# A change to a kernel

A Trainium2 kernel in raw Bass for eight cores. Each change is traced through the code before it is run; then its result is given, and at the end why.

## The reference

~~~python
import jax, jax.numpy as jnp
from jax import lax
import numpy as np
D_MODEL = 1024
BATCH = 16
SEQ = 2048
DEPTH = 2
N_MIXERS = 2
N_HGRN_LAYERS = (DEPTH + N_MIXERS - 1) // N_MIXERS
N_CONV_LAYERS = DEPTH // N_MIXERS
MEM_LEN = 256
HGRN_HEADS = 8
HGRN_DIM = D_MODEL // HGRN_HEADS
HGRN_CHUNK = 64
CONV_WIDTH = 31
XATTN_HEADS = 4
XATTN_DIM = D_MODEL // XATTN_HEADS
D_FF = 2816
RMS_EPS = 1e-6
LN_EPS = 1e-5
kernel_name = "hgrn2_conformer_conv_interleaved_macaron_memxattn"
def rms_norm(x, g):
    xf = x.astype(jnp.float32)
    y = xf * lax.rsqrt(jnp.mean(xf * xf, axis=-1, keepdims=True) + RMS_EPS)
    return (y * g.astype(jnp.float32)).astype(x.dtype)
def layer_norm(x, g, b):
    xf = x.astype(jnp.float32)
    mu = jnp.mean(xf, axis=-1, keepdims=True)
    var = jnp.mean(jnp.square(xf - mu), axis=-1, keepdims=True)
    y = (xf - mu) * lax.rsqrt(var + LN_EPS)
    return (y * g.astype(jnp.float32) + b.astype(jnp.float32)).astype(x.dtype)
def swiglu_ffn(h, w_in, w_out):
    gate, up = jnp.split(h @ w_in, 2, axis=-1)
    return (jax.nn.silu(gate) * up) @ w_out
def hgrn2_mixer(h, w_in, head_norm, w_out, lb):
    B, S, D = h.shape
    n_chunks = S // HGRN_CHUNK
    f32 = jnp.float32
    q, f, i, g = jnp.split(h @ w_in, 4, axis=-1)
    q = jax.nn.silu(q.astype(f32))
    ff = f.astype(f32)
    lbf = lb.astype(f32)
    log_forget = jnp.log(lbf + (1.0 - lbf) * jax.nn.sigmoid(ff))
    k = (1.0 - lbf) * jax.nn.sigmoid(-ff)
    v = i.astype(f32)
    def to_chunks(t):
        return t.reshape(B, n_chunks, HGRN_CHUNK, HGRN_HEADS, HGRN_DIM).transpose(1, 0, 3, 2, 4)
    causal = jnp.tril(jnp.ones((HGRN_CHUNK, HGRN_CHUNK), dtype=bool))
    def chunk_step(state, inp):
        qb, kb, vb, gb = inp
        G = jnp.cumsum(gb, axis=2)
        o_inter = jnp.einsum('bhtk,bhkv->bhtv', qb * jnp.exp(G), state)
        diff = G[:, :, :, None, :] - G[:, :, None, :, :]
        decay = jnp.exp(jnp.where(causal[None, None, :, :, None], diff, -jnp.inf))
        scores = jnp.einsum('bhtk,bhsk,bhtsk->bhts', qb, kb, decay)
        o_intra = jnp.einsum('bhts,bhsv->bhtv', scores, vb)
        G_last = G[:, :, -1:, :]
        k_dec = kb * jnp.exp(G_last - G)
        new_state = state * jnp.exp(G_last[:, :, 0, :, None]) + jnp.einsum('bhsk,bhsv->bhkv', k_dec, vb)
        return new_state, o_inter + o_intra
    state0 = jnp.zeros((B, HGRN_HEADS, HGRN_DIM, HGRN_DIM), f32)
    _, o = lax.scan(chunk_step, state0, (to_chunks(q), to_chunks(k), to_chunks(v), to_chunks(log_forget)))
    o = o.transpose(1, 0, 3, 2, 4).reshape(B, S, HGRN_HEADS, HGRN_DIM).astype(h.dtype)
    o = rms_norm(o, head_norm.reshape(HGRN_HEADS, HGRN_DIM)).reshape(B, S, D)
    o = o * jax.nn.silu(g)
    return o @ w_out
def conformer_conv_mixer(h, w_in, b_in, dw, dw_b, ln_g, ln_b, w_out, b_out):
    D = h.shape[-1]
    a, gate = jnp.split(h @ w_in + b_in, 2, axis=-1)
    u = a * jax.nn.sigmoid(gate)
    u = lax.conv_general_dilated(
        u, dw.astype(u.dtype)[:, None, :], window_strides=(1,),
        padding=[(CONV_WIDTH - 1, 0)],
        dimension_numbers=('NWC', 'WIO', 'NWC'), feature_group_count=D) + dw_b
    u = jax.nn.silu(layer_norm(u, ln_g, ln_b))
    return u @ w_out + b_out
def memory_cross_attention(h, mem_n, wq, wkv, wo):
    B, S, D = h.shape
    q = (h @ wq).reshape(B, S, XATTN_HEADS, XATTN_DIM)
    k, v = jnp.split(mem_n @ wkv, 2, axis=-1)
    k = k.reshape(B, MEM_LEN, XATTN_HEADS, XATTN_DIM)
    v = v.reshape(B, MEM_LEN, XATTN_HEADS, XATTN_DIM)
    s = jnp.einsum('bshd,bmhd->bhsm', q, k).astype(jnp.float32) * (XATTN_DIM ** -0.5)
    p = jax.nn.softmax(s, axis=-1).astype(v.dtype)
    o = jnp.einsum('bhsm,bmhd->bshd', p, v).reshape(B, S, D)
    return o @ wo
def setup_inputs(seed: int = 0) -> dict:
    key = jax.random.key(seed)
    ks = iter(jax.random.split(key, 40))
    D, F, L = D_MODEL, D_FF, DEPTH
    nA, nB = N_HGRN_LAYERS, N_CONV_LAYERS
    def w(shape, fan_in):
        return jax.random.normal(next(ks), shape, jnp.float32) * (fan_in ** -0.5)
    def gain(shape):
        return 1.0 + 0.02 * jax.random.normal(next(ks), shape, jnp.float32)
    def bias(shape):
        return 0.02 * jax.random.normal(next(ks), shape, jnp.float32)
    return {
        "x": jax.random.normal(next(ks), (BATCH, SEQ, D), jnp.float32),
        "mem": jax.random.normal(next(ks), (BATCH, MEM_LEN, D), jnp.float32),
        "ffn1_norm": gain((L, D)),
        "ffn1_w_in": w((L, D, 2 * F), D),
        "ffn1_w_out": w((L, F, D), F),
        "mix_norm": gain((L, D)),
        "hgrn_w_in": w((nA, D, 4 * D), D),
        "hgrn_head_norm": gain((nA, D)),
        "hgrn_w_out": w((nA, D, D), D),
        "hgrn_lb_logits": 0.1 * jax.random.normal(next(ks), (nA + 1, D), jnp.float32),
        "conv_w_in": w((nB, D, 2 * D), D),
        "conv_b_in": bias((nB, 2 * D)),
        "conv_dw": w((nB, CONV_WIDTH, D), CONV_WIDTH),
        "conv_dw_b": bias((nB, D)),
        "conv_ln_g": gain((nB, D)),
        "conv_ln_b": bias((nB, D)),
        "conv_w_out": w((nB, D, D), D),
        "conv_b_out": bias((nB, D)),
        "xattn_norm": gain((L, D)),
        "xattn_wq": w((L, D, D), D),
        "xattn_wkv": w((L, D, 2 * D), D),
        "xattn_wo": w((L, D, D), D),
        "ffn2_norm": gain((L, D)),
        "ffn2_w_in": w((L, D, 2 * F), D),
        "ffn2_w_out": w((L, F, D), F),
        "mem_norm": gain((D,)),
        "final_norm": gain((D,)),
    }
def reference(x, mem, ffn1_norm, ffn1_w_in, ffn1_w_out, mix_norm,
              hgrn_w_in, hgrn_head_norm, hgrn_w_out, hgrn_lb_logits,
              conv_w_in, conv_b_in, conv_dw, conv_dw_b, conv_ln_g, conv_ln_b, conv_w_out, conv_b_out,
              xattn_norm, xattn_wq, xattn_wkv, xattn_wo,
              ffn2_norm, ffn2_w_in, ffn2_w_out, mem_norm, final_norm):
    mem_n = rms_norm(mem, mem_norm)
    lower_bounds = jnp.cumsum(jax.nn.softmax(hgrn_lb_logits.astype(jnp.float32), axis=0), axis=0)
    h = x
    for layer in range(DEPTH):
        h = h + 0.5 * swiglu_ffn(rms_norm(h, ffn1_norm[layer]), ffn1_w_in[layer], ffn1_w_out[layer])
        hn = rms_norm(h, mix_norm[layer])
        j = layer // N_MIXERS
        if layer % N_MIXERS == 0:
            mixed = hgrn2_mixer(hn, hgrn_w_in[j], hgrn_head_norm[j], hgrn_w_out[j], lower_bounds[j])
        else:
            mixed = conformer_conv_mixer(hn, conv_w_in[j], conv_b_in[j], conv_dw[j], conv_dw_b[j],
                                         conv_ln_g[j], conv_ln_b[j], conv_w_out[j], conv_b_out[j])
        h = h + mixed.astype(h.dtype)
        h = h + memory_cross_attention(rms_norm(h, xattn_norm[layer]), mem_n,
                                       xattn_wq[layer], xattn_wkv[layer], xattn_wo[layer])
        h = h + 0.5 * swiglu_ffn(rms_norm(h, ffn2_norm[layer]), ffn2_w_in[layer], ffn2_w_out[layer])
    return rms_norm(h, final_norm)
~~~

## The kernel

This version passes the check below. Parts that the changes do not touch are left out, as marked.

~~~python
import numpy as np
import concourse.bass as bass
import concourse.mybir as mybir
from concourse.bass_utils import run_bass_kernel_spmd
F32 = mybir.dt.float32
BF16 = mybir.dt.bfloat16
AF = mybir.ActivationFunctionType
ALU = mybir.AluOpType
D = 1024
KC = 8
FF = 2816
FC = 22
MEM = 256
CW = 31
PAD = 32
N_CORES = 8
RMS_EPS = 1e-6
LN_EPS = 1e-5
PG = 256
SILU = "silu_and_others"
LNEXP = "natural_log_exp_and_others"
SIGM = "sigmoid_and_others"
ENGS = ("pe", "act", "dve", "pool", "sp")
class Bank:
    __slots__ = ("vid", "i", "n", "lo")
    def __init__(self, vid, n, lo):
        self.vid = vid
        self.i = None
        self.n = n
        self.lo = lo
class Prog:
    XLAT = 195.0
    OVERLAP = 95.0
    PE_LAT = 260.0
    DMA_LAT = 1600.0
    DMA_BW = 285.0
    NBANK = 8
    MAX_HOLD = 4
    TBL_COST = 1300.0
    TBL_AGE = 6000.0
    TBL_LOOK = 1300.0
    def __init__(self):
        self.ops = []
        self.last_w = {}
        self.readers = {}
        self.nbank = 0
        self.bank_ops = {}
    def bank(self, n=1, lo=0):
        b = Bank(self.nbank, n, lo)
        self.nbank += 1
        return b
    def op(self, eng, fn, reads=(), writes=(), dma=False, d=None, nbytes=0, tbl=None, part=False, after=(), brk=False, chain=None):
        idx = len(self.ops)
        deps = set(after)
        bank = None
        for k in reads:
            w = self.last_w.get(k)
            if w is not None:
                deps.add(w)
            if k[0] == "ps":
                bank = k[1]
                self.bank_ops.setdefault(bank, []).append(idx)
        for k in writes:
            w = self.last_w.get(k)
            if w is not None:
                deps.add(w)
            deps.update(self.readers.get(k, ()))
            if k[0] == "ps":
                bank = k[1]
                self.bank_ops.setdefault(bank, []).append(idx)
        deps.discard(idx)
        if d is None:
            d = {"pe": 216.0, "act": 597.0, "dve": 690.0, "pool": 1270.0, "sp": 60.0}[eng]
            if dma and eng == "pool":
                d = 550.0
        if eng == "act" or eng == "dve":
            d -= self.OVERLAP
        self.ops.append(dict(eng=eng, fn=fn, deps=deps, dma=dma, signal=False, d=d, bank=bank, nbytes=nbytes, tbl=tbl, part=part, brk=brk, chain=chain))
        for k in reads:
            self.readers.setdefault(k, set()).add(idx)
        for k in writes:
            self.last_w[k] = idx
            self.readers[k] = set()
        return idx
# ... lines 85 to 271 left out
    def emit(self, sems, dma_sems):
# ... lines 273 to 327 left out
        def semobj(s):
            return dma_sems[s[1]] if s[0] == "dma" else sems[s[1]]
# ... lines 330 to 362 left out
        return run
class ABuf:
    def __init__(self, arena, off_bytes, n, dtype):
        esz = 4 if dtype == F32 else 2
        assert off_bytes % 4 == 0
        nb = n * esz
        assert nb % 4 == 0
        self.off = off_bytes
        self.esz = esz
        self.n = n
        a = arena[:, off_bytes // 4:(off_bytes + nb) // 4]
        self.ap = a if dtype == F32 else a.bitcast(BF16)
        assert tuple(self.ap.shape) == (128, n), (self.ap.shape, n)
    def keys(self, lo=0, hi=None):
        hi = self.n if hi is None else hi
        b0 = self.off + lo * self.esz
        b1 = self.off + hi * self.esz
        return [("pg", i) for i in range(b0 // PG, (b1 - 1) // PG + 1)]
class Carver:
    def __init__(self, arena, nbytes):
        self.arena = arena
        self.nbytes = nbytes
        self.off = 0
    base = 0
    def reset(self):
        self.off = self.base
    def take(self, n, dtype):
        esz = 4 if dtype == F32 else 2
        nb = (n * esz + PG - 1) // PG * PG
        assert self.off + nb <= self.nbytes, ("arena overflow", self.off, nb, self.nbytes)
        b = ABuf(self.arena, self.off, n, dtype)
        self.off += nb
        return b
def build(T=2048, NSEQ=2, stages=None, dump=None):
    NT = T // 128
    NB = T // 512
    ALL = ["ffn1_0", "mix_0", "xattn_0", "ffn2_0", "ffn1_1", "mix_1", "xattn_1", "ffn2_1", "final"]
    stages = ALL if stages is None else stages
    nc = bass.Bass("TRN2", target_bir_lowering=False)
    def din(name, shape):
        return nc.dram_tensor(name, list(shape), F32, kind="ExternalInput").ap()
    x_d = din("x", [NSEQ, T, D])
    mem_d = din("mem", [NSEQ, MEM, D])
    ffn_norm_d = [din("ffn1_norm", [2, D]), din("ffn2_norm", [2, D])]
    ffn_win_d = [din("ffn1_w_in", [2, FC, 128, 2048]), din("ffn2_w_in", [2, FC, 128, 2048])]
    ffn_wout_d = [din("ffn1_w_out", [2, FC, 128, D]), din("ffn2_w_out", [2, FC, 128, D])]
    mix_norm_d = din("mix_norm", [2, D])
    hg_win_d = din("hgrn_w_in", [KC, 128, 4 * KC * 128])
    vec_d = din("vecs_in", [128, 64])
    hg_wout_d = din("hgrn_w_out", [1, D, D])
    cv_win_d = din("conv_w_in", [KC, 128, 2 * KC * 128])
    cv_tp_d = din("conv_tp", [4 * KC, 128, 8 * 2 * 128])
    cv_wout_d = din("conv_w_out", [2, 128, KC * 512])
    cv_bout_d = din("conv_b_out", [1, D])
    xa_norm_d = din("xattn_norm", [2, D])
    xa_wq_d = din("xattn_wq", [2, 2, 128, KC * 512])
    xa_wkv_d = din("xattn_wkv", [2, 4, 128, KC * 512])
    xa_wo_d = din("xattn_wo", [2, 2, 128, KC * 512])
    mem_norm_d = din("mem_norm", [D])
    fin_norm_d = din("final_norm", [D])
    y_d = nc.dram_tensor("y", [NSEQ, T, D], F32, kind="ExternalOutput").ap()
    dbg_d = nc.dram_tensor("dbg", [128, 8, 512], F32, kind="ExternalOutput").ap() if dump is not None else None
    HNT_B = KC * T * 2
    ARENA_B = HNT_B + 92 * 1024
    from contextlib import ExitStack
    es = ExitStack()
    with es:
        def sb(name, shape, dt):
            return es.enter_context(nc.sbuf_tensor(name, list(shape), dt))
        h = sb("h", [128, NT, D], F32)
        arena = sb("arena", [128, ARENA_B // 4], F32)
        gB = sb("gB", [128, 2, D], F32)
        hn_tok = sb("hn_tok", [128, 2, D], BF16)
        junk = sb("junk", [128, D], BF16)
# ... lines 437 to 445 left out
        ps = es.enter_context(nc.psum_tensor("ps", [128, 8, 512], F32))
        sems = {e: es.enter_context(nc.semaphore("s_" + e)) for e in ENGS}
        dma_sems = [es.enter_context(nc.semaphore("dq%d" % i)) for i in range(24)]
        block = es.enter_context(nc.Block())
        P = Prog()
        CV = Carver(arena, ARENA_B)
        CV.base = HNT_B
        hnT_buf = ABuf(arena, 0, KC * T, BF16)
        hnT = hnT_buf.ap.rearrange("p (c t) -> p c t", t=T)
        identf_b = ABuf(arena, ARENA_B - 16384, 128, F32)
        onesf_b = ABuf(arena, ARENA_B - 16384 + 512, 128, F32)
        identf, onesf = identf_b.ap, onesf_b.ap
        memt_buf = ABuf(arena, HNT_B + 57344 if T == 2048 else ARENA_B - 8192, 2 * D, F32)
        memt = memt_buf.ap.rearrange("p (t d) -> p t d", d=D)
        V_L0, V_L1, V_HN, V_BA, V_BG, V_DWB, V_LNG, V_LNB, V_LB, V_NHO, V_MID, V_LHO = range(12)
        def psk(b):
            return [("ps", b)]
        def psb(b):
            return ps[:, b.i, :]
        def psb16(b):
            return ps[:, b.i, :].bitcast(BF16)
        def load_x_tile(sq, tt, after=()):
            return P.op("sp", lambda e: e.dma_start(out=h[:, tt, :], in_=x_d[sq, tt * 128:(tt + 1) * 128, :]), writes=[("h", tt)], dma=True, nbytes=1 << 19, after=after)
        P.op("pool", lambda e: e.memset(identf[:], 0.0), writes=identf_b.keys(), d=280)
        P.op("pool", lambda e: e.affine_select(out=identf[:], in_=identf[:], pattern=[[-1, 128]], compare_op=ALU.not_equal, fill=1.0, base=0, channel_multiplier=1), reads=identf_b.keys(), writes=identf_b.keys(), d=280)
        P.op("pool", lambda e: e.tensor_copy(out=ident[:], in_=identf[:]), reads=identf_b.keys(), writes=["ident"], d=280)
        P.op("pool", lambda e: e.memset(onesf[:], 1.0), writes=onesf_b.keys(), d=280)
        P.op("pool", lambda e: e.tensor_copy(out=ones[:], in_=onesf[:]), reads=onesf_b.keys(), writes=["ones"], d=280)
        P.op("pool", lambda e: e.affine_select(out=onesf[:], in_=onesf[:], pattern=[[1, 128]], compare_op=ALU.is_ge, fill=0.0, base=0, channel_multiplier=-1), reads=onesf_b.keys(), writes=onesf_b.keys(), d=280)
        P.op("pool", lambda e: e.tensor_copy(out=maskT[:], in_=onesf[:]), reads=onesf_b.keys(), writes=["maskT"], d=280)
        P.op("pool", lambda e: e.memset(avg32[:], 1.0 / 32), writes=["avg32"], d=200)
        P.op("pool", lambda e: e.memset(mhalf[:], -0.5), writes=["mhalf"], d=100)
        def load_gain(slot, src, after=()):
            P.op("sp", lambda e: e.dma_start(out=gB[:, slot, :], in_=src.partition_broadcast(128)), writes=[("gB", slot)], dma=True, nbytes=1 << 19, after=after)
        gslot = [0]
        early = stages and stages[0] == "ffn1_0"
# ... lines 482 to 487 left out
        def norm_stats(src_tile_ap, col, rkeys):
            P.op("act", lambda e: e.activation(out=junk[:], in_=src_tile_ap, func=AF.Square, accum_out=stat[:, 0, col:col + 1]), reads=rkeys, writes=[("ss", col)], d=1235, chain="junk")
        def rstd_of(c0, n, key):
            P.op("pool", lambda e: e.tensor_scalar(out=stat[:, 1, c0:c0 + n], in0=stat[:, 0, c0:c0 + n], scalar1=1.0 / D, scalar2=RMS_EPS, op0=ALU.mult, op1=ALU.add), reads=[("ss", c) for c in range(c0, c0 + n)], writes=[("sd", key)], d=280)
            P.op("pool", lambda e: e.tensor_tensor(out=stat[:, 2, c0:c0 + n], in0=stat[:, 1, c0:c0 + n], in1=mhalf[:, 0:n], op=ALU.pow), reads=[("sd", key), "mhalf"], writes=[("rstd", key)], d=640)
        def begin_norm(gain_src, after=()):
            g = gslot[0] % 2
            gslot[0] += 1
            load_gain(g, gain_src, after)
            return g
        def tile_rstd(tt):
            norm_stats(h[:, tt, :], tt, [("h", tt)])
            rstd_of(tt, 1, tt)
        def block_rstd(blk):
            for tt in range(blk * 4, blk * 4 + 4):
                tile_rstd(tt)
        def norm_block(blk, g, skip_rstd=False):
            if not skip_rstd:
                block_rstd(blk)
# ... lines 507 to 521 left out
        def final_block(blk, g, sq_i):
            for tt in range(blk * 4, blk * 4 + 4):
# ... lines 524 to 528 left out
                if sq_i + 1 < NSEQ:
                    load_x_tile(sq_i + 1, tt)
        def hnT_keys(blk):
            if blk not in hk_cache:
                hk_cache[blk] = [k for c in range(KC) for k in hnT_buf.keys(c * T + blk * 512, c * T + (blk + 1) * 512)]
            return hk_cache[blk]
        hk_cache = {}
        def wload(dst_ap, src_ap, wkeys, after=()):
            return P.op("pool", lambda e: e.dma_start(out=dst_ap, in_=src_ap), writes=wkeys, dma=True, nbytes=int(np.prod(dst_ap.shape)) * 4, after=after)
        def add_to_h(tt, half, b):
            P.op("dve", lambda e: e.tensor_tensor(out=h[:, tt, half * 512:(half + 1) * 512], in0=psb(b), in1=h[:, tt, half * 512:(half + 1) * 512], op=ALU.add),
                 reads=psk(b) + [("h", tt)], writes=[("h", tt)])
        SUPERS = [4, 4, 2, 4, 4, 4]
        class Ffn:
            def __init__(self, which, layer, ends=(False, False)):
                CV.reset()
                order = [(k, p) for k in range(len(SUPERS)) for p in range(NB // 2)]
# ... lines 546 to 573 left out
            def load(self, after=()):
                c = self.loaded
                if c >= len(self.seq):
                    return None
                self.loaded += 1
                u = self.wu[c % 4]
                return wload(u.ap[:, 0:2048], self.win[self.seq[c]], u.keys(0, 2048), after)
            def load_out(self, after=()):
                c = self.oloaded
                if c >= len(self.seq):
                    return None
                self.oloaded += 1
                return wload(self.wo[c % 4].ap, self.wout[self.seq[c]], self.wo[c % 4].keys(), after)
            def mix(self):
# ... lines 588 to 592 left out
                def q(i):
                    return u.ap[:, i * 512:(i + 1) * 512], u.keys(i * 512, (i + 1) * 512)
                for o, i0, i1, op in ((4, 3, 2, ALU.add), (5, 4, 0, ALU.subtract), (3, 0, 3, ALU.subtract), (6, 1, 5, ALU.subtract)):
                    P.op("dve", lambda e, o=o, i0=i0, i1=i1, op=op: e.tensor_tensor(out=q(o)[0], in0=q(i0)[0], in1=q(i1)[0], op=op), reads=q(i0)[1] + q(i1)[1], writes=q(o)[1], d=425)
        def x_half(kh, blk):
            return hnT[:, kh * 4:(kh + 1) * 4, blk * 512:(blk + 1) * 512], [k for c in range(kh * 4, kh * 4 + 4) for k in hnT_buf.keys(c * T + blk * 512, c * T + (blk + 1) * 512)]
        def mix_x(F, p):
            t0, t1 = 2 * p, 2 * p + 1
            tb = [(b.ap.rearrange("p (k n) -> p k n", n=512), b.keys()) for b in F.tb[p]]
            b11, b12, b21, b22 = x_half(0, t0), x_half(0, t1), x_half(1, t0), x_half(1, t1)
            for o, i0, i1 in ((tb[0], b12, b11), (b12, b22, b12), (tb[1], b22, tb[0]), (tb[2], b21, tb[1])):
                P.op("dve", lambda e, o=o, i0=i0, i1=i1: e.tensor_tensor(out=o[0], in0=i0[0], in1=i1[0], op=ALU.subtract), reads=i0[1] + i1[1], writes=o[1], d=1200)
        def emit_ffn(which, layer, hook, F=None):
            F = F or Ffn(which, layer, (which == 0 and layer == 0, which == 1 and layer == 1))
# ... lines 607 to 609 left out
            final_of = {p: g for g, (p, members, rel) in enumerate(F.groups)}
            def blk_mm(bank, ui, slot, x, start):
                u = F.wu[ui]
                for k in range(4):
                    P.op("pe", lambda e, bank=bank, k=k: e.matmul(psb(bank), lhsT=u.ap[:, slot * 512 + k * 128:slot * 512 + (k + 1) * 128], rhs=x[0][:, k, :], start=(start and k == 0), stop=(k == 3), skip_group_check=not start),
                         reads=u.keys(slot * 512, (slot + 1) * 512) + x[1], writes=psk(bank), brk=(k == 0))
            def snap(bank, s):
                P.op("act", lambda e: e.activation(out=s.ap, in_=psb(bank), func=AF.Copy), reads=psk(bank), writes=s.keys())
            def add(bank, s, o):
                P.op("dve", lambda e: e.tensor_tensor(out=o.ap, in0=psb(bank), in1=s.ap, op=ALU.add), reads=psk(bank) + s.keys(), writes=o.keys())
            def silu(s, o):
                P.op("act", lambda e: e.activation(out=o.ap, in_=s.ap, func=AF.Silu), reads=s.keys(), writes=o.keys(), tbl=SILU, d=640)
# ... lines 622 to 636 left out
            SLOT = {1: 0, 2: 1, 3: 6, 4: 2, 5: 4, 6: 5, 7: 3}
            def prod(q, n, bank, start):
                blk_mm(bank, q.u, SLOT[n], q.x[n], start)
            def period(q, m):
# ... lines 641 to 656 left out
                if m:
                    prod(m, 4, m.A, False)
                    P.op("dve", lambda e: e.tensor_tensor(out=m.act.ap[:, 0:512], in0=psb(m.A), in1=m.sg[0].ap, op=ALU.mult), reads=psk(m.A) + m.sg[0].keys(), writes=m.act.keys(0, 512))
                    prod(m, 3, m.E, False)
                    add(m.E, m.snap[1], m.snap[1])
                    silu(m.snap[1], m.sg[1])
                    P.op("dve", lambda e: e.tensor_tensor(out=m.act.ap[:, 512:1024], in0=m.up.ap, in1=m.sg[1].ap, op=ALU.mult), reads=m.up.keys() + m.sg[1].keys(), writes=m.act.keys(512, 1024), d=425)
            def outtile(grp, t8, half):
# ... lines 665 to 668 left out
                for j, (c, act) in enumerate(members):
                    wo = F.wo[c % 4]
                    P.op("pe", lambda e, j=j, wo=wo, act=act: e.matmul(psb(bo), lhsT=act.ap[:, t8 * 128:(t8 + 1) * 128], rhs=wo.ap[:, half * 512:(half + 1) * 512], start=(j == 0), stop=(j == n - 1)),
                         reads=act.keys(t8 * 128, (t8 + 1) * 128) + wo.keys(half * 512, (half + 1) * 512), writes=psk(bo))
                P.op("dve", lambda e: e.scalar_tensor_tensor(out=h[:, tt, half * 512:(half + 1) * 512], in0=psb(bo), scalar=0.5, in1=h[:, tt, half * 512:(half + 1) * 512], op0=ALU.mult, op1=ALU.add),
                     reads=psk(bo) + [("h", tt)], writes=[("h", tt)])
            todo = []
# ... lines 676 to 685 left out
            def load_super():
                nxt = [members for p, members, rel in F.groups if members[0] == F.oloaded]
                for _ in (nxt[0] if nxt else ()):
                    F.load_out()
            def drain(k):
                for _ in range(min(k, len(todo))):
                    todo.pop(0)()
# ... lines 693 to 699 left out
            for i in range(len(sets) + 1):
                q = make(i) if i < len(sets) else None
                if q is not None and q.p not in mixed_x:
                    mixed_x.add(q.p)
                    mix_x(F, q.p)
                period(q, old)
# ... lines 706 to 711 left out
                drain(8)
                if old is not None:
                    members.append((old.c, old.act))
                    if old.c == F.groups[old.g][1][-1]:
                        drain(len(todo))
                        assert F.oloaded > old.c
                        queue_out((old.p, members), old.g)
                        members = []
                old = q
            drain(len(todo))
        def emit_xattn(layer, hook):
            wq_d = xa_wq_d[layer]
            wkv_d = xa_wkv_d[layer]
            wo_d = xa_wo_d[layer]
            CV.reset()
            wkv = [CV.take(KC * 512, BF16) for _ in range(2)]
            wo = CV.take(KC * D, BF16)
            oT = CV.take(KC * 512, BF16)
            wq = CV.take(KC * D, BF16)
            kT = CV.take(KC * MEM, BF16)
            vsb = CV.take(2 * D, BF16)
            qT = CV.take(KC * 512, BF16)
            expT = [CV.take(2 * 512, BF16) for _ in range(2)]
            rB = [CV.take(512, F32) for _ in range(2)]
            wqv = wq.ap.rearrange("p (f k n) -> p f k n", f=2, n=512)
            wov = wo.ap.rearrange("p (f k n) -> p f k n", f=2, n=512)
            kTv = kT.ap.rearrange("p (c m) -> p c m", m=MEM)
            vv = vsb.ap.rearrange("p (t n) -> p t n", n=D)
            qTv = qT.ap.rearrange("p (c n) -> p c n", n=512)
            oTv = oT.ap.rearrange("p (c n) -> p c n", n=512)
            def load_kvblk(i):
                wload(wkv[i % 2].ap.rearrange("p (k n) -> p k n", n=512), wkv_d[i].rearrange("p (k n) -> p k n", n=512), wkv[i % 2].keys())
            load_kvblk(0)
            load_kvblk(1)
            for hf in range(2):
                wload(wqv[:, hf], wq_d[hf].rearrange("p (k n) -> p k n", n=512), wq.keys(hf * KC * 512, (hf + 1) * KC * 512))
            for i in range(4):
                wv = wkv[i % 2].ap.rearrange("p (k n) -> p k n", n=512)
                if i < 2:
                    for c4 in range(4):
                        b = P.bank()
                        for k in range(KC):
                            P.op("pe", lambda e, b=b, k=k, c4=c4, wv=wv: e.matmul(ps[:, b.i, 0:MEM], lhsT=wv[:, k, c4 * 128:(c4 + 1) * 128], rhs=memnT[:, k, :], start=(k == 0), stop=(k == KC - 1)),
                                 reads=wkv[i % 2].keys() + ["memnT"], writes=psk(b), d=110)
                        P.op("act", lambda e, b=b, c=i * 4 + c4: e.activation(out=kTv[:, c, :], in_=ps[:, b.i, 0:MEM], func=AF.Copy, scale=float(256 ** -0.5)), reads=psk(b), writes=kT.keys())
                else:
                    for mt in range(2):
                        b = P.bank()
                        for k in range(KC):
                            P.op("pe", lambda e, b=b, k=k, mt=mt, wv=wv: e.matmul(psb(b), lhsT=memnT[:, k, mt * 128:(mt + 1) * 128], rhs=wv[:, k, :], start=(k == 0), stop=(k == KC - 1)),
                                 reads=wkv[i % 2].keys() + ["memnT"], writes=psk(b))
                        P.op("dve", lambda e, b=b, mt=mt, i=i: e.tensor_copy(out=vv[:, mt, (i - 2) * 512:(i - 1) * 512], in_=psb(b)), reads=psk(b), writes=vsb.keys())
                if i + 2 < 4:
                    load_kvblk(i + 2)
            for hf in range(2):
                wload(wov[:, hf], wo_d[hf].rearrange("p (k n) -> p k n", n=512), wo.keys(hf * KC * 512, (hf + 1) * KC * 512))
            xi = [0]
            def qproj(blk):
                for c in range(KC):
                    b = P.bank()
                    for k in range(KC):
                        P.op("pe", lambda e, b=b, k=k, c=c: e.matmul(psb(b), lhsT=wqv[:, c // 4, k, (c % 4) * 128:(c % 4 + 1) * 128], rhs=hnT[:, k, blk * 512:(blk + 1) * 512], start=(k == 0), stop=(k == KC - 1)),
                             reads=wq.keys() + hnT_keys(blk), writes=psk(b))
                    if c % 2 == 0:
                        P.op("act", lambda e, b=b, c=c: e.activation(out=qTv[:, c, :], in_=psb(b), func=AF.Copy), reads=psk(b), writes=qT.keys(c * 512, (c + 1) * 512))
                    else:
                        P.op("dve", lambda e, b=b, c=c: e.tensor_copy(out=qTv[:, c, :], in_=psb(b)), reads=psk(b), writes=qT.keys(c * 512, (c + 1) * 512))
            def woproj(blk):
                for t4 in range(4):
                    tt = blk * 4 + t4
                    for half in range(2):
                        b = P.bank()
                        for c in range(KC):
                            P.op("pe", lambda e, b=b, c=c, t4=t4, half=half: e.matmul(psb(b), lhsT=oTv[:, c, t4 * 128:(t4 + 1) * 128], rhs=wov[:, half, c, :], start=(c == 0), stop=(c == KC - 1)),
                                 reads=oT.keys() + wo.keys(), writes=psk(b))
                        add_to_h(tt, half, b)
            pend_hook = [None]
            qproj(0)
            for blk in range(NB):
                def scores(hh, xs):
                    ev = expT[xs].ap.rearrange("p (t n) -> p t n", n=512)
                    for mt in range(2):
                        b = P.bank()
                        for j in range(2):
                            c = 2 * hh + j
                            P.op("pe", lambda e, b=b, j=j, c=c, mt=mt: e.matmul(psb(b), lhsT=kTv[:, c, mt * 128:(mt + 1) * 128], rhs=qTv[:, c, :], start=(j == 0), stop=(j == 1)),
                                 reads=kT.keys() + qT.keys(c * 512, (c + 1) * 512), writes=psk(b))
                        P.op("act", lambda e, b=b, mt=mt, ev=ev: e.activation(out=ev[:, mt, :], in_=psb(b), func=AF.Exp), reads=psk(b), writes=expT[xs].keys(mt * 512, (mt + 1) * 512), tbl=LNEXP)
                def attend(hh, xs):
                    ev = expT[xs].ap.rearrange("p (t n) -> p t n", n=512)
                    bd = P.bank()
                    for mt in range(2):
                        P.op("pe", lambda e, bd=bd, mt=mt, ev=ev: e.matmul(psb(bd), lhsT=ones[:], rhs=ev[:, mt, :], start=(mt == 0), stop=(mt == 1)),
                             reads=expT[xs].keys() + ["ones"], writes=psk(bd))
                    P.op("act", lambda e, bd=bd, xs=xs: e.activation(out=rB[xs].ap, in_=psb(bd), func=AF.Ln), reads=psk(bd), writes=rB[xs].keys(), tbl=LNEXP)
                    P.op("act", lambda e, xs=xs: e.activation(out=rB[xs].ap, in_=rB[xs].ap, func=AF.Exp, scale=-1.0), reads=rB[xs].keys(), writes=rB[xs].keys(), tbl=LNEXP)
                    for j in range(2):
                        c = 2 * hh + j
                        b = P.bank()
                        for mt in range(2):
                            P.op("pe", lambda e, b=b, c=c, mt=mt, ev=ev: e.matmul(psb(b), lhsT=vv[:, mt, c * 128:(c + 1) * 128], rhs=ev[:, mt, :], start=(mt == 0), stop=(mt == 1)),
                                 reads=vsb.keys() + expT[xs].keys(), writes=psk(b))
                        P.op("dve", lambda e, b=b, c=c, xs=xs: e.tensor_tensor(out=oTv[:, c, :], in0=psb(b), in1=rB[xs].ap, op=ALU.mult), reads=psk(b) + rB[xs].keys(), writes=oT.keys(c * 512, (c + 1) * 512))
                scores(0, 0)
                for hh in range(4):
                    if hh + 1 < 4:
                        scores(hh + 1, (hh + 1) % 2)
                    attend(hh, hh % 2)
                if blk + 1 < NB:
                    qproj(blk + 1)
                if pend_hook[0] is not None:
                    hook(pend_hook[0])
                    pend_hook[0] = None
                woproj(blk)
                if hasattr(hook, "pre"):
                    hook.pre(blk)
                pend_hook[0] = blk
            hook(pend_hook[0])
        def emit_conv(hook):
            NBK = T // 32
            RL = NBK + 2
            HB = NB // 2
            NEX = 4
            UPB = 4224
            EX = HNT_B
            SB = EX + 12288
            WI = EX + 20480
            US = WI + 8192
            UP = US + 3072
            U2 = HNT_B + 40960
            assert UP + 2 * UPB <= U2
            U6 = U2 + 6 * NB * 2048
            assert U6 + 4096 <= ARENA_B
            def at(pos, n, dt):
                return ABuf(arena, pos, n, dt)
            uP = [at(UP + i * UPB, 32 * RL, BF16) for i in range(2)]
            ex = [at(EX + i, 8 * 2 * 128, BF16) for i in (0, 4096, 16384, 8192)]
# ... lines 849 to 851 left out
            wout = [[at(p, 4 * 512, BF16) for p in pp] for pp in ((EX + 16384, UP), (WI + 4096,))]
            hF = ABuf(arena, 0, KC * T // 2, F32)
            hFv = hF.ap.rearrange("p (c t) -> p c t", t=T // 2)
            def hv(r, blk):
                return hFv[:, r:r + 2, blk * 256:(blk + 1) * 256], [k for q in (r, r + 1) for k in hF.keys(q * T // 2 + blk * 256, q * T // 2 + (blk + 1) * 256)]
            def pair(ap):
                return ap.rearrange("p (a n) -> p a n", n=256)
            def in_hn(c, blk):
                return c == 7 or (c == 6 and blk < HB)
            def u2f(c, blk):
                return at(U2 + (blk * 6 + c) * 2048 if c < 6 else U6 + (blk - HB) * 2048, 512, F32)
            def u2v(c, blk):
                if in_hn(c, blk):
                    return hv(2 * (7 - c), blk)
                q = u2f(c, blk)
                return pair(q.ap), q.keys()
            def yv(c, blk):
                if in_hn(c, blk):
                    r = 2 * (7 - c)
                    return hnT[:, r, blk * 512:(blk + 1) * 512], hnT_buf.keys(r * T + blk * 512, r * T + (blk + 1) * 512)
                q = u2f(c, blk)
                return q.ap.bitcast(BF16)[:, 0:512], q.keys(0, 256)
            def lnbuf(r, hf):
                lo = hf * 512 if T // 2 > 512 else 0
                return hFv[:, r, lo:lo + 512], hF.keys(r * T // 2 + lo, r * T // 2 + lo + 512)
            g = gslot[0] % 2
# ... lines 878 to 881 left out
            def bout_add(tt):
                P.op("pool", lambda e: e.tensor_tensor(out=h[:, tt, :], in0=h[:, tt, :], in1=gB[:, g, :], op=ALU.add), reads=[("h", tt), ("gB", g)], writes=[("h", tt)], d=2360)
            def load_wi(c):
                wload(wi[c % 2].ap, cv_win_d[c], wi[c % 2].keys())
            def exq(c, qd):
                if c < KC - 1:
                    return ex[qd].ap, ex[qd].keys()
                if qd == 0:
                    return gB[:, g, :].bitcast(BF16), [("gB", g)]
                q = wi[0] if qd == 1 else ex[qd - 2]
                return q.ap, q.keys()
            def load_ex(c, qd):
                ap, k = exq(c, qd)
                wload(ap, cv_tp_d[4 * c + qd], k)
# ... lines 896 to 939 left out
                def src():
                    return ps[:, b.i:b.i + 4, :].rearrange("p a n -> p (a n)")[:, 0:32 * NBK].rearrange("p (j b) -> p b j", b=NBK)
# ... lines 942 to 959 left out
            ALLB = list(range(NB))
            HALF = [ALLB[:HB], ALLB[HB:]]
            def pre(c):
                if 0 < c < KC - 1:
                    load_wi(c + 1)
                for tt in range(min(3 * c * NT // 16, NT), min(3 * (c + 1) * NT // 16, NT)):
                    bout_add(tt)
            def ln(hf):
                r0, r1 = 32 * HALF[hf][0], 32 * (HALF[hf][-1] + 1)
                (m, mk), (v, vk) = lnbuf(6, hf), lnbuf(7, hf)
                P.op("act", lambda e: e.activation(out=m[r0:r1, :], in_=ps[r0:r1, bs.i, :], func=AF.Copy, scale=1.0 / D), reads=psk(bs), writes=mk)
                P.op("dve", lambda e: e.tensor_tensor(out=v[r0:r1, :], in0=m[r0:r1, :], in1=m[r0:r1, :], op=ALU.mult), reads=mk, writes=vk, d=600)
                P.op("dve", lambda e: e.scalar_tensor_tensor(out=v[r0:r1, :], in0=ps[r0:r1, bq.i, :], scalar=1.0 / D, in1=v[r0:r1, :], op0=ALU.mult, op1=ALU.subtract), reads=psk(bq) + vk, writes=vk)
                P.op("act", lambda e: e.activation(out=v[r0:r1, :], in_=v[r0:r1, :], func=AF.Ln, bias=LN_EPS), reads=vk, writes=vk, tbl=LNEXP)
                P.op("act", lambda e: e.activation(out=v[r0:r1, :], in_=v[r0:r1, :], func=AF.Exp, scale=-0.5), reads=vk, writes=vk, tbl=LNEXP)
# ... lines 975 to 1003 left out
            def load_wout(half, q):
                wload(woutv[half][q][0], cv_wout_d[half][:, q * 2048:(q + 1) * 2048], woutv[half][q][1])
# ... lines 1006 to 1032 left out
        def emit_hgrn(hook, mid=None):
            CV.reset()
            HG = 4
# ... lines 1036 to 1038 left out
            SQ, TH, LF, G = [[CV.take(512, F32) for _ in range(2)] for _ in range(4)]
# ... lines 1040 to 1047 left out
            def load_head(hd):
                s = hd % 2
                v = wi[s].ap.rearrange("p (a k n) -> p a k n", a=4, n=128)
                for a in (1, 0, 3, 2):
                    wload(v[:, a], hg_win_d[hd][:, a * KC * 128:(a + 1) * KC * 128].rearrange("p (k n) -> p k n", n=128), wi[s].keys(a * KC * 128, (a + 1) * KC * 128))
            def load_wo(hd):
                wload(wo[hd % HG].ap, hg_wout_d[0][hd * 128:(hd + 1) * 128, :], wo[hd % HG].keys())
            def ch(buf):
                return buf.ap.rearrange("p (t n) -> p t n", n=128)
# ... lines 1057 to 1060 left out
                def grp(a):
                    bb = P.bank()
                    for k in range(KC):
                        P.op("pe", lambda e, bb=bb, a=a, k=k: e.matmul(psb(bb), lhsT=v[:, a, k, :], rhs=hnT[:, k, blk * 512:(blk + 1) * 512], start=(k == 0), stop=(k == KC - 1)),
                             reads=wi[s].keys(a * KC * 128, (a + 1) * KC * 128) + hnT_keys(blk), writes=psk(bb))
                    return bb
# ... lines 1067 to 1191 left out
        for sq_i in range(NSEQ):
# ... lines 1193 to 1206 left out
            def store_block(blk, sq_i=sq_i):
                for tt in range(blk * 4, blk * 4 + 4):
                    P.op("sp", lambda e, tt=tt: e.dma_start(out=y_d[sq_i, tt * 128:(tt + 1) * 128, :], in_=h[:, tt, :]), reads=[("h", tt)], writes=[("y", sq_i, tt)], dma=True)
                    if sq_i + 1 < NSEQ:
                        load_x_tile(sq_i + 1, tt)
            def tail_hook_factory(sq_i=sq_i):
                if has_final:
                    gf = begin_norm(fin_norm_d)
                    return lambda blk: final_block(blk, gf, sq_i)
                return store_block
            if not seq_stages:
                hk = tail_hook_factory()
                for blk in range(NB):
                    hk(blk)
            else:
                g0 = g_first if early and sq_i == 0 else begin_norm(seq_stages[0][0])
                for blk in range(NB):
                    norm_block(blk, g0)
                for i, (gsrc, emit_fn) in enumerate(seq_stages):
                    if i + 1 < len(seq_stages):
                        gn = begin_norm(seq_stages[i + 1][0], (x_at[-1],) if sq_i == 0 and i == 0 else ())
                        pre_done = set()
                        def hk(blk, gn=gn, pre_done=pre_done):
                            norm_block(blk, gn, skip_rstd=(blk in pre_done))
                        def hk_pre(blk, pre_done=pre_done):
                            block_rstd(blk)
                            pre_done.add(blk)
                        hk.pre = hk_pre
                    else:
# ... lines 1236 to 1239 left out
        def _(e):
            run("sp", e)
        @block.scalar
        def _(e):
            run("act", e)
        @block.vector
        def _(e):
            run("dve", e)
        @block.gpsimd
        def _(e):
            run("pool", e)
        @block.tensor
        def _(e):
            run("pe", e)
        build.stats = P.stats
    return nc
_PASS = ["mem", "ffn1_norm", "ffn2_norm", "mix_norm", "hgrn_w_out", "conv_b_out", "xattn_norm", "mem_norm", "final_norm"]
def conv_toeplitz(dw):
    pad = np.concatenate([dw, np.zeros((1, D), dw.dtype)], axis=0)
    s = np.arange(32)[:, None]
    t = np.arange(32)[None, :]
    tap = np.stack([CW - 1 - (t - s), CW - 1 - (t + 32 - s)])
    tap = np.where((tap >= 0) & (tap < CW), tap, CW)
    w = pad[tap]
    w = w.reshape(2, 32, 32, KC, 4, 4, 8).transpose(3, 5, 4, 1, 6, 0, 2)
    e = np.zeros((KC, 4, 4, 32, 8, 2, 4, 32), dw.dtype)
    for q in range(4):
        e[:, :, q, :, :, :, q, :] = w[:, :, q]
    return e.reshape(4 * KC, 128, 8 * 2 * 128)
def host_inputs(inputs):
    a = {k: np.ascontiguousarray(np.asarray(inputs[k], dtype=np.float32)) for k in ["x"] + _PASS}
    w = np.asarray(inputs["conv_w_in"], dtype=np.float32)[0].reshape(KC, 128, 2, KC, 128)
    a["conv_w_in"] = np.ascontiguousarray(w.transpose(3, 1, 2, 0, 4)).reshape(KC, 128, 2 * KC * 128)
    w = np.asarray(inputs["conv_w_out"], dtype=np.float32)[0].reshape(KC, 128, 2, 512)
    a["conv_w_out"] = np.ascontiguousarray(w.transpose(2, 1, 0, 3)).reshape(2, 128, KC * 512)
    for f in ("ffn1", "ffn2"):
        w = np.asarray(inputs[f + "_w_in"], dtype=np.float32).reshape(2, 2, 4, 128, 2, FC, 128)
        w = w.transpose(0, 5, 3, 4, 1, 2, 6).reshape(2, FC, 128, 4, 512)
        a[f + "_w_in"] = np.ascontiguousarray(w[:, :, :, (0, 1, 3, 2)]).reshape(2, FC, 128, 2048)
        a[f + "_w_out"] = np.ascontiguousarray(np.asarray(inputs[f + "_w_out"], dtype=np.float32)).reshape(2, FC, 128, D)
    w = np.asarray(inputs["hgrn_w_in"], dtype=np.float32)[0].reshape(KC, 128, 4, KC, 128)
    a["hgrn_w_in"] = np.ascontiguousarray(w.transpose(3, 1, 2, 0, 4)).reshape(KC, 128, 4 * KC * 128)
    for n, m in (("xattn_wq", 2), ("xattn_wkv", 4), ("xattn_wo", 2)):
        w = np.asarray(inputs[n], dtype=np.float32).reshape(2, KC, 128, m, 512)
        a[n] = np.ascontiguousarray(w.transpose(0, 3, 2, 1, 4)).reshape(2, m, 128, KC * 512)
    v = [inputs["hgrn_lb_logits"][0], inputs["hgrn_lb_logits"][1], inputs["hgrn_head_norm"][0], inputs["conv_b_in"][0][:D],
         inputs["conv_b_in"][0][D:], inputs["conv_dw_b"][0], inputs["conv_ln_g"][0], inputs["conv_ln_b"][0]]
    v = np.stack([np.asarray(q, dtype=np.float32).reshape(KC, 128) for q in v])
    a["vecs_in"] = np.ascontiguousarray(v.transpose(2, 0, 1)).reshape(128, 64)
    a["conv_tp"] = conv_toeplitz(np.asarray(inputs["conv_dw"], dtype=np.float32)[0])
    return a
def kernel(**inputs):
    arrs = host_inputs(inputs)
    B, T, _ = arrs["x"].shape
    nseq = B // N_CORES
    nc = build(T=T, NSEQ=nseq)
    in_maps = []
    for c in range(N_CORES):
        m = dict(arrs)
        m["x"] = np.ascontiguousarray(arrs["x"][c * nseq:(c + 1) * nseq])
        m["mem"] = np.ascontiguousarray(arrs["mem"][c * nseq:(c + 1) * nseq])
        in_maps.append(m)
    res = run_bass_kernel_spmd(nc, in_maps, core_ids=list(range(N_CORES)))
    return np.concatenate([r["y"] for r in res.results], axis=0).astype(np.float32)
~~~

## The check

Each version is built for the chip and then run in the instruction-level simulator with its race detector on. The run must end, and the outputs must be finite and agree with the reference within bounds. A version can fail by a data race, a semaphore race, a deadlock, NaN or inf, wrong values, a read of memory that it has not written, or a refusal by the build. The simulator fills memory that was never written with NaN and refuses most reads of bytes that still belong to an earlier tile.

## Change 1, to the kernel above

~~~diff
--- before.py
+++ after.py
@@ -415,7 +415,7 @@
     cv_wout_d = din("conv_w_out", [2, 128, KC * 512])
     cv_bout_d = din("conv_b_out", [1, D])
     xa_norm_d = din("xattn_norm", [2, D])
-    xa_wq_d = din("xattn_wq", [2, 2, 128, KC * 512])
+    xa_wq_d = din("xattn_wq", [2, 4, 128, 2048])
     xa_wkv_d = din("xattn_wkv", [2, 4, 128, KC * 512])
     xa_wo_d = din("xattn_wo", [2, 2, 128, KC * 512])
     mem_norm_d = din("mem_norm", [D])
@@ -727,24 +727,31 @@
             wkv = [CV.take(KC * 512, BF16) for _ in range(2)]
             wo = CV.take(KC * D, BF16)
             oT = CV.take(KC * 512, BF16)
-            wq = CV.take(KC * D, BF16)
+            wqu = [CV.take(7 * 512, BF16) for _ in range(2)]
+            snap = [CV.take(512, F32)]
             kT = CV.take(KC * MEM, BF16)
             vsb = CV.take(2 * D, BF16)
-            qT = CV.take(KC * 512, BF16)
+            qT = CV.take(KC * 1024, BF16)
             expT = [CV.take(2 * 512, BF16) for _ in range(2)]
             rB = [CV.take(512, F32) for _ in range(2)]
-            wqv = wq.ap.rearrange("p (f k n) -> p f k n", f=2, n=512)
+            snap += [CV.take(512, F32) for _ in range(2)]
+            base = wkv[0].off
+            tbq = [ABuf(arena, base + j * 4096, 4 * 512, BF16) for j in range(3)]
+            snap += [ABuf(arena, base + 12288 + j * 2048, 512, F32) for j in range(2)]
             wov = wo.ap.rearrange("p (f k n) -> p f k n", f=2, n=512)
             kTv = kT.ap.rearrange("p (c m) -> p c m", m=MEM)
             vv = vsb.ap.rearrange("p (t n) -> p t n", n=D)
-            qTv = qT.ap.rearrange("p (c n) -> p c n", n=512)
+            qTv = qT.ap.rearrange("p (c n) -> p c n", n=1024)
             oTv = oT.ap.rearrange("p (c n) -> p c n", n=512)
             def load_kvblk(i):
                 wload(wkv[i % 2].ap.rearrange("p (k n) -> p k n", n=512), wkv_d[i].rearrange("p (k n) -> p k n", n=512), wkv[i % 2].keys())
             load_kvblk(0)
             load_kvblk(1)
-            for hf in range(2):
-                wload(wqv[:, hf], wq_d[hf].rearrange("p (k n) -> p k n", n=512), wq.keys(hf * KC * 512, (hf + 1) * KC * 512))
+            def load_q(i):
+                if i < 2 * NB:
+                    wload(wqu[i % 2].ap[:, 0:2048], wq_d[i % 4], wqu[i % 2].keys(0, 2048))
+            load_q(0)
+            load_q(1)
             for i in range(4):
                 wv = wkv[i % 2].ap.rearrange("p (k n) -> p k n", n=512)
                 if i < 2:
@@ -766,16 +773,59 @@
             for hf in range(2):
                 wload(wov[:, hf], wo_d[hf].rearrange("p (k n) -> p k n", n=512), wo.keys(hf * KC * 512, (hf + 1) * KC * 512))
             xi = [0]
-            def qproj(blk):
-                for c in range(KC):
-                    b = P.bank()
-                    for k in range(KC):
-                        P.op("pe", lambda e, b=b, k=k, c=c: e.matmul(psb(b), lhsT=wqv[:, c // 4, k, (c % 4) * 128:(c % 4 + 1) * 128], rhs=hnT[:, k, blk * 512:(blk + 1) * 512], start=(k == 0), stop=(k == KC - 1)),
-                             reads=wq.keys() + hnT_keys(blk), writes=psk(b))
-                    if c % 2 == 0:
-                        P.op("act", lambda e, b=b, c=c: e.activation(out=qTv[:, c, :], in_=psb(b), func=AF.Copy), reads=psk(b), writes=qT.keys(c * 512, (c + 1) * 512))
-                    else:
-                        P.op("dve", lambda e, b=b, c=c: e.tensor_copy(out=qTv[:, c, :], in_=psb(b)), reads=psk(b), writes=qT.keys(c * 512, (c + 1) * 512))
+            def qpair(p):
+                t0, t1 = 2 * p, 2 * p + 1
+                tb = [(q.ap.rearrange("p (k n) -> p k n", n=512), q.keys()) for q in tbq]
+                b11, b12, b21, b22 = x_half(0, t0), x_half(0, t1), x_half(1, t0), x_half(1, t1)
+                for o, i0, i1 in ((tb[0], b12, b11), (b12, b22, b12), (tb[1], b22, tb[0]), (tb[2], b21, tb[1])):
+                    P.op("dve", lambda e, o=o, i0=i0, i1=i1: e.tensor_tensor(out=o[0], in0=i0[0], in1=i1[0], op=ALU.subtract), reads=i0[1] + i1[1], writes=o[1], d=1220)
+                xs = {1: b11, 2: b21, 3: b22, 4: tb[2], 5: tb[0], 6: tb[1], 7: b12}
+                slot = {1: 0, 2: 1, 3: 6, 4: 2, 5: 4, 6: 5, 7: 3}
+                def mixq(u):
+                    def q(i):
+                        return u.ap[:, i * 512:(i + 1) * 512], u.keys(i * 512, (i + 1) * 512)
+                    for o, i0, i1, op in ((4, 3, 2, ALU.add), (5, 4, 0, ALU.subtract), (3, 0, 3, ALU.subtract), (6, 1, 5, ALU.subtract)):
+                        P.op("dve", lambda e, o=o, i0=i0, i1=i1, op=op: e.tensor_tensor(out=q(o)[0], in0=q(i0)[0], in1=q(i1)[0], op=op), reads=q(i0)[1] + q(i1)[1], writes=q(o)[1], d=425)
+                def prod(st, n, bank, start):
+                    u, x = st["u"], xs[n]
+                    for k in range(4):
+                        P.op("pe", lambda e, k=k: e.matmul(psb(bank), lhsT=u.ap[:, slot[n] * 512 + k * 128:slot[n] * 512 + (k + 1) * 128], rhs=x[0][:, k, :], start=(start and k == 0), stop=(k == 3), skip_group_check=not start),
+                             reads=u.keys(slot[n] * 512, (slot[n] + 1) * 512) + x[1], writes=psk(bank), brk=(k == 0))
+                def snp(bank, z):
+                    P.op("act", lambda e: e.activation(out=z.ap, in_=psb(bank), func=AF.Copy), reads=psk(bank), writes=z.keys())
+                def dst(c, j):
+                    return qTv[:, c, j * 512:(j + 1) * 512], qT.keys(c * 1024 + j * 512, c * 1024 + (j + 1) * 512)
+                def addq(bank, z, o):
+                    P.op("dve", lambda e: e.tensor_tensor(out=o[0], in0=psb(bank), in1=z.ap, op=ALU.add), reads=psk(bank) + z.keys(), writes=o[1])
+                m = None
+                for c in range(5):
+                    q = None
+                    if c < 4:
+                        i = 4 * p + c
+                        q = dict(c=c, u=wqu[i % 2], A=P.bank(), B=P.bank(), E=P.bank(), s=[snap[(3 * i + j) % 5] for j in range(3)])
+                        mixq(q["u"])
+                        prod(q, 1, q["A"], True)
+                        snp(q["A"], q["s"][0])
+                    if m:
+                        prod(m, 7, m["A"], False)
+                        snp(m["A"], m["s"][2])
+                    if q:
+                        prod(q, 5, q["E"], True)
+                    if m:
+                        addq(m["E"], m["s"][2], dst(m["c"] + 4, 1))
+                    if q:
+                        prod(q, 2, q["B"], True)
+                        addq(q["B"], q["s"][0], dst(c, 0))
+                        prod(q, 6, q["A"], False)
+                        snp(q["A"], q["s"][1])
+                    if m:
+                        prod(m, 4, m["A"], False)
+                        o = dst(m["c"] + 4, 0)
+                        P.op("act", lambda e, m=m, o=o: e.activation(out=o[0], in_=psb(m["A"]), func=AF.Copy), reads=psk(m["A"]), writes=o[1])
+                        prod(m, 3, m["E"], False)
+                        addq(m["E"], m["s"][1], dst(m["c"], 1))
+                        load_q(4 * p + m["c"] + 2)
+                    m = q
             def woproj(blk):
                 for t4 in range(4):
                     tt = blk * 4 + t4
@@ -786,7 +836,7 @@
                                  reads=oT.keys() + wo.keys(), writes=psk(b))
                         add_to_h(tt, half, b)
             pend_hook = [None]
-            qproj(0)
+            qpair(0)
             for blk in range(NB):
                 def scores(hh, xs):
                     ev = expT[xs].ap.rearrange("p (t n) -> p t n", n=512)
@@ -794,8 +844,8 @@
                         b = P.bank()
                         for j in range(2):
                             c = 2 * hh + j
-                            P.op("pe", lambda e, b=b, j=j, c=c, mt=mt: e.matmul(psb(b), lhsT=kTv[:, c, mt * 128:(mt + 1) * 128], rhs=qTv[:, c, :], start=(j == 0), stop=(j == 1)),
-                                 reads=kT.keys() + qT.keys(c * 512, (c + 1) * 512), writes=psk(b))
+                            P.op("pe", lambda e, b=b, j=j, c=c, mt=mt: e.matmul(psb(b), lhsT=kTv[:, c, mt * 128:(mt + 1) * 128], rhs=qTv[:, c, blk % 2 * 512:(blk % 2 + 1) * 512], start=(j == 0), stop=(j == 1)),
+                                 reads=kT.keys() + qT.keys(c * 1024 + blk % 2 * 512, c * 1024 + (blk % 2 + 1) * 512), writes=psk(b))
                         P.op("act", lambda e, b=b, mt=mt, ev=ev: e.activation(out=ev[:, mt, :], in_=psb(b), func=AF.Exp), reads=psk(b), writes=expT[xs].keys(mt * 512, (mt + 1) * 512), tbl=LNEXP)
                 def attend(hh, xs):
                     ev = expT[xs].ap.rearrange("p (t n) -> p t n", n=512)
@@ -817,8 +867,8 @@
                     if hh + 1 < 4:
                         scores(hh + 1, (hh + 1) % 2)
                     attend(hh, hh % 2)
-                if blk + 1 < NB:
-                    qproj(blk + 1)
+                if blk % 2 == 1 and blk + 1 < NB:
+                    qpair((blk + 1) // 2)
                 if pend_hook[0] is not None:
                     hook(pend_hook[0])
                     pend_hook[0] = None
@@ -1279,7 +1329,10 @@
         a[f + "_w_out"] = np.ascontiguousarray(np.asarray(inputs[f + "_w_out"], dtype=np.float32)).reshape(2, FC, 128, D)
     w = np.asarray(inputs["hgrn_w_in"], dtype=np.float32)[0].reshape(KC, 128, 4, KC, 128)
     a["hgrn_w_in"] = np.ascontiguousarray(w.transpose(3, 1, 2, 0, 4)).reshape(KC, 128, 4 * KC * 128)
-    for n, m in (("xattn_wq", 2), ("xattn_wkv", 4), ("xattn_wo", 2)):
+    w = np.asarray(inputs["xattn_wq"], dtype=np.float32).reshape(2, 2, 4, 128, 2, 4, 128)
+    w = w.transpose(0, 5, 3, 4, 1, 2, 6).reshape(2, 4, 128, 4, 512)
+    a["xattn_wq"] = np.ascontiguousarray(w[:, :, :, (0, 1, 3, 2)]).reshape(2, 4, 128, 2048)
+    for n, m in (("xattn_wkv", 4), ("xattn_wo", 2)):
         w = np.asarray(inputs[n], dtype=np.float32).reshape(2, KC, 128, m, 512)
         a[n] = np.ascontiguousarray(w.transpose(0, 3, 2, 1, 4)).reshape(2, m, 128, KC * 512)
     v = [inputs["hgrn_lb_logits"][0], inputs["hgrn_lb_logits"][1], inputs["hgrn_head_norm"][0], inputs["conv_b_in"][0][:D],
~~~

### Trace

1. Hunks in order.
- `xa_wq_d` becomes `[2, 4, 128, 2048]`.
- Arena: `wq` gives way to `wqu` (2 × 3584 bf16), `snap` (5 × 512 fp32), doubled `qT`; `tbq` and `snap[3:5]` alias `wkv`.
- `qTv` gets `n=1024`.
- `load_q` fills `wqu[i % 2]` from `wq_d[i % 4]`.
- `qproj` becomes `qpair`: seven products, banks A, B, E, overwrites part of `hnT`.
- `qpair(0)` replaces `qproj(0)`.
- `scores` slices `qTv` and its keys by `blk % 2`.
- `qpair((blk + 1) // 2)` after odd blocks.
- Host relayout of `xattn_wq`.

Left out in part: `emit`, `run`, the scheduler and bank assignment, `norm_block`; nothing below rests on them.

2. Does the arena hold? The limit above `HNT_B` is 92 × 1024 = 94208 bytes. Takes: `wkv` 16384, `wo` 16384, `oT` 8192, `wqu` 14336, `snap[0]` 2048, `kT` 4096, `vsb` 4096, `qT` 16384, `expT` 4096, `rB` 4096, `snap[1:3]` 4096. Running sum: 16384, 32768, 40960, 55296, 57344, 61440, 65536, 81920, 86016, 90112, 94208. The assert is `self.off + nb <= self.nbytes`, and 94208 meets it with equality. `kT` still starts at offset 57344, as before, where `memt_buf` sits.

3. Is the aliasing of `wkv` ordered? `tbq` covers base+0..12288, `snap[3]`, `snap[4]` base+12288..16384, exactly `wkv[0]` and `wkv[1]`. Keys are page numbers. The K/V matmuls declare `reads=wkv[i % 2].keys()`, and `deps.update(self.readers.get(k, ()))` puts every later write to those pages behind them. The first reader of each `tbq` and `snap` buffer follows its writer in `qpair`.

4. Is the algebra right? The host gives slots 0..3 = (j,kh) = (0,0), (0,1), (1,1), (1,0): A11, A12, A22, A21. `mixq`: slot 4 = A21+A22 = S1, slot 5 = S1−A11 = S2, slot 3 = A11−A21 = S3, slot 6 = A12−S2 = S4. Inputs: `tb[0]` = B12−B11 = T1, `b12` = B22−B12 = T3, `tb[1]` = B22−T1 = T2, `tb[2]` = B21−T2.
- P1 = A11·B11 starts A; snap s0.
- P5 = S1·T1 starts E. P2 = A12·B21 starts B; `dst(c, 0)` = P2+P1 = C11.
- A += P6 = S2·T2; s1 = P1+P6.
- Next trip: A += P7 = S3·T3; s2 = P1+P6+P7. `dst(c+4, 1)` = P5+s2 = C22.
- A += P4 = A22·(B21−T2): `dst(c+4, 0)` = C21. E += P3 = S4·B22, plus s1: `dst(c, 1)` = C12.

Scalar test, A11..A22 = 1,2,3,4 and B11,B12,B21,B22 = 5,6,7,8: P1=5, P6=6·7=42, P7=−2·2=−4, P5=7, P4=0, P3=−4·8=−32. C21=43, C22=50, C12=47+7−32=22, all equal to the direct product. Feature j·512+c·128 lands in chunk j·4+c, which `dst` uses.

5. Do the accumulations keep their bits? The Trainium skill, PSUM — Partial Sum Buffer, states that a first matmul clears the written-bits of its own bank only and that reads by ScalarE or VectorE leave them alone. A, B, E are distinct banks, each started once with `start=True`. Reads and later matmuls share `psk(bank)`, so each continued matmul waits for the reader. At most q's three and m's two banks are live, five of eight.

6. Do the snap slots collide? i=0 uses 0,1,2; i=1 uses 3,4,0; i=2 uses 1,2,3; i=7 uses 1,2,3. Trip c=1: q writes 3, m writes 2 and reads it, q reads 3, writes 4, m reads 1. Trip c=2: q writes 1 (read last in trip 1), m writes 0, q writes 2, m reads 4. In general m needs s1 = 3i+1 and s2 = 3i+2 while q writes 3i+3 and 3i+4, four distinct residues mod 5.

7. Do the weight slots hold? `load_q(4 * p + m["c"] + 2)` follows m's last product and targets m's own `wqu`, ordered by the reader keys. p=0 loads 2,3,4,5; p=1 starts at i=4, loads 6,7, and `i < 2 * NB` = 8 drops 8,9. Each reload restores slots 0..3, including the overwritten slot 3. Inside `prod` the lambda closes over `u`, `x`, `n`, `bank`, `start`, locals of that call.

8. Is overwriting `b12` in `hnT` safe? In `emit_xattn` only `qpair` reads `hnT`. `qpair(1)` is recorded at blk=1, before `hook(0)`; the hooks for blocks 2 and 3 come later and are ordered by `hnT_buf.keys`. The new DVE ops read bf16 SBUF pairs from partition 0, or one PSUM input plus SBUF. All legal.

9. When is `blk` read in the new `scores` matmul? The line is `lambda e, b=b, j=j, c=c, mt=mt: e.matmul(..., rhs=qTv[:, c, blk % 2 * 512:(blk % 2 + 1) * 512], ...)`. `blk` is not among the defaults, and it is no parameter of `scores(hh, xs)`. It is the loop variable of `for blk in range(NB):` in `emit_xattn`. `P.op` stores `fn=fn` without calling it; the calls happen in `run("pe", e)` after all stages are recorded. The old `qproj(blk)` and `woproj(blk)` take `blk` as a parameter, so they are bound per call; this one is not. At emission `blk` = NB−1 = 3, so every `scores` matmul reads columns 512:1024. The `reads=` keys are evaluated at record time with the true `blk`.

10. Per block:
- blk=0: keys name columns 0:512, the instruction reads 512:1024, the queries of block 1.
- blk=1: keys and operand agree.
- blk=2: keys name half 0, the operand is half 1, block 3's queries.
- blk=3: agree.

Wrong values for blocks 0 and 2 are certain on every schedule.

11. Is the misdirected read ordered? `scores(0, 0)` at blk=0 reads chunks 0 and 1, half 1, and declares pages of half 0 (1024 bytes per half, four separate pages). Half 0 of chunk 0 is written by `addq(q["B"], q["s"][0], dst(c, 0))` in trip 0, chunk 1 in trip 1. Half 1 is written by `addq(m["E"], m["s"][1], dst(m["c"], 1))`: chunk 0 at the end of trip 1, chunk 1 at the end of trip 2, both later DVE ops than the declared ones. No dependency ties the matmul to them. PE could learn of them only through other waits. Chunk 3, half 1, is the last op of `qpair`, read by `scores(1, 1)`, which waits only for the trip-3 write of half 0; no PE op between them waits on that last `addq` by a printed key, except by chance through bank reuse. A DVE write and a PE read of the same `qT` bytes stand unordered. If the read runs first, those bytes are unwritten or left from an earlier stage; in the first layer the range was probably used by earlier stages.

12. Weighing. Space, aliasing, algebra, banks, snaps and weight slots close. The late-bound `blk` makes a pass impossible. Wrong values show only at the end of the run; the unordered PE read of `qT` half 1 against the DVE `addq` write comes in the first `xattn_0` block and should be met by the race detector first. It depends somewhat on the schedule, so wrong values rank second and an unwritten read third. The forecast is a data race on `qT`.

Verdict before the run: it fails with a data race (chance of passing: 3 in 100).

### Result

The version produced NaN or inf.

~~~text
NonfiniteError: arena has 116 nan elements, 0.177001953125%
~~~

## Trying a fix

Steps 9 to 11 found this: the late-bound `blk`. The message's 116 nan at 0.177001953125% make 65536 elements, 128 × 512, the shape of the `scores` operand from `qTv`. Its undeclared half was likely still an earlier stage's fp32 bytes: as bf16, about 127 NaNs.

~~~diff
--- before.py
+++ after.py
@@ -845,5 +845,5 @@
                         for j in range(2):
                             c = 2 * hh + j
-                            P.op("pe", lambda e, b=b, j=j, c=c, mt=mt: e.matmul(psb(b), lhsT=kTv[:, c, mt * 128:(mt + 1) * 128], rhs=qTv[:, c, blk % 2 * 512:(blk % 2 + 1) * 512], start=(j == 0), stop=(j == 1)),
+                            P.op("pe", lambda e, b=b, j=j, c=c, mt=mt, blk=blk: e.matmul(psb(b), lhsT=kTv[:, c, mt * 128:(mt + 1) * 128], rhs=qTv[:, c, blk % 2 * 512:(blk % 2 + 1) * 512], start=(j == 0), stop=(j == 1)),
                                  reads=kT.keys() + qT.keys(c * 1024 + blk % 2 * 512, c * 1024 + (blk % 2 + 1) * 512), writes=psk(b))
                         P.op("act", lambda e, b=b, mt=mt, ev=ev: e.activation(out=ev[:, mt, :], in_=psb(b), func=AF.Exp), reads=psk(b), writes=expT[xs].keys(mt * 512, (mt + 1) * 512), tbl=LNEXP)
~~~

With `blk=blk` each matmul reads the half that its `reads=` keys name, so it waits for the matching `addq` or copy and uses its own block's queries. The other new lambdas take their values from parameters, defaults or locals of one call. Space stays at 94208 bytes. What remains is a fault that the NaN hid: the rounding of bf16 sums in the seven products, or the left-out scheduler with five live banks. Both look unlikely. Chance of passing: 91 in 100.

The patched version passed the check.

The pass confirms that binding `blk` removes the NaN and brings the outputs within bounds; the patched version was not run on a chip. It does not show which stage left the bytes, nor that they were fp32; both remain guesses at left-out lines. The patch cures the fault: operand and keys name the same half, no dependency is added and no overlap given up. The printed lines show no second place to mend.

## Why change 1 failed

`P.op` stores `fn=fn`, so a free loop variable in a lambda takes its last value, while `reads=` is evaluated at record time. For this matmul, which passes no `after=` or `chain=`, the dependencies that `P.op` records order only what the keys name. Before the change the lambda read `qTv[:, c, :]`, with no `blk` in it. A chip would be harmed too: on any schedule blocks 0 and 2 use other blocks' queries or stale bytes.

The trace in hindsight. Steps 9 to 11 found the cause; the ranking in step 12 failed. Step 1's "nothing below rests on them" was false, because which report comes first depends on the scheduler that is left out. Step 11 also called the last `addq` the last op of `qpair`, although `load_q(5)` is recorded after it; this does not change the finding. Step 11 wrote "those bytes are unwritten or left from an earlier stage" and did not ask what such bytes are as bf16. Step 12 then assumed, unchecked, that the conflict "should be met by the race detector first", and listed no NaN outcome. With the read running first, the stale operand is consumed before the conflicting write exists, which is likely why the NaN report came first.

The printed code pointed there: the stages share one arena, which `Carver.reset` hands out again, `ABuf` views it as fp32 or through `bitcast(BF16)`, and `emit_hgrn` takes fp32 buffers from it. Stale bytes of another dtype can hold NaN patterns.

The deciding steps 2 to 8 hold on a recount: the arena total, the scalar test and the slots. The wrong values and the unordered read that the trace named share this one cause, and the patched version shows neither in the check.

To carry over. Where ops are recorded as lambdas and emitted later, check that every loop variable in a changed operand keeps its record-time value, as a default, a parameter or a local of one call, so that the operand matches its declared keys. If a read can precede its writer in an arena shared by fp32 and bf16 buffers, follow the stale bytes: they can show as NaN before a race is reported.
